# A change to a kernel

A Trainium2 kernel in Tile. Each change is traced through the code before it is run; then its result is given, and at the end why.

## The inputs

From the reference program:

~~~python
D_MODEL = 1024
BATCH = 1
SEQ = 256
DEPTH = 2
CHUNK = 64
Q_BLOCK = 128
P_DIM = 256
MLA_HEADS = 8
MLA_NOPE = 64
MLA_ROPE = 32
MLA_V = 64
Q_LORA = 256
KV_LORA = 256
ROPE_BASE = 10000.0
SB_HEADS = 8
SB_DIM = 64
FOX_HEADS = 16
FOX_DIM = 64
D_FF = ((-(-8 * D_MODEL // 3)) + 255) // 256 * 256
DEEPNORM_ALPHA = (2.0 * DEPTH) ** 0.25
DEEPNORM_BETA = (8.0 * DEPTH) ** -0.25
N_EVEN = (DEPTH + 1) // 2
N_ODD = DEPTH // 2
IN_A = Q_LORA + KV_LORA + MLA_ROPE
IN_B = 3 * SB_HEADS * SB_DIM
IN_C = 3 * FOX_HEADS * FOX_DIM + FOX_HEADS
MIX_A = MLA_HEADS * MLA_V + SB_HEADS * SB_DIM
MIX_C = FOX_HEADS * FOX_DIM
DEPTH_2 = 1
D_MIX = D_MODEL
RET_HEADS = 4
RET_DK = 128
RET_DV = 128
RET_CHUNK = 128
NSA_HEADS = 8
NSA_KV_GROUPS = 2
NSA_HPG = NSA_HEADS // NSA_KV_GROUPS
NSA_DH = 64
CMP_LEN = 32
CMP_STRIDE = 16
CMP_HID = 256
SEL_BLOCK = 64
SEL_TOPN = 16
WINDOW = 512
FORCED_SCORE = 1e9
ROPE_THETA = 10000.0
PEER_HEADS = 8
PEER_NKEYS = 128
PEER_TOPK = 16
PEER_DQ = 256
def setup_inputs(seed=0):
    out = dict(first_inputs(seed))
    for name, value in second_inputs(seed + 1).items():
        if name != "x":
            out[name + "_2"] = value
    return out
def setup_inputs(seed=0):
    import zlib
    import numpy as np
    out = dict(_drawn_inputs(seed))
    spreads = {}
    factors = {'a_q_norm': 8.0,
     'a_kv_norm': 8.0,
     'ple_b_gate': 8.0,
     'b_ada_2': 3.448,
     'g_norm_mix_2': 8.0,
     'pe_cmp_k_2': 8.0,
     'pe_cmp_v_2': 8.0,
     'w_cmp_k1_2': 3.569,
     'b_cmp_k1_2': 8.0,
     'w_cmp_k2_2': 3.546,
     'b_cmp_v1_2': 40.966,
     'g_norm_ffn_2': 7.647,
     'g_norm_final_2': 7.789}
    for name, (base, spread) in spreads.items():
        noise = np.random.default_rng([zlib.crc32(name.encode()), seed]).standard_normal(out[name].shape)
        drawn = base * np.exp(spread * noise) if base else spread * noise
        out[name] = __import__('jax').numpy.asarray(drawn.astype(out[name].dtype))
    for name, factor in factors.items():
        out[name] = (out[name] * factor).astype(out[name].dtype)
    return out
~~~

## The kernel

This version passes the check below. Parts that the changes do not touch are left out, as marked.

~~~python
import math
from contextlib import ExitStack
import numpy as np
import concourse.bass as bass
import concourse.tile as tile
from concourse import mybir
F32 = mybir.dt.float32
F32R = mybir.dt.float32r
BF = mybir.dt.bfloat16
U32 = mybir.dt.uint32
AF = mybir.ActivationFunctionType
ALU = mybir.AluOpType
# ... lines 13 to 18 left out
D = 1024
# ... lines 20 to 33 left out
ROWS = ["ln1g0", "ln1b0", "ln2g0", "ln2b0", "pleb0", "ln1g1", "ln1b1", "ln2g1", "ln2b1", "pleb1",
# ... lines 35 to 118 left out
def prep(z):
# ... lines 120 to 151 left out
    for l in range(2):
# ... lines 153 to 155 left out
        ch = np.zeros((2, 6, 128, 2048), np.float32)
# ... lines 157 to 168 left out
    sp = np.split(w, np.cumsum([512, 512, 512, 512, 512, 128, 128, 128, 128, 128, 128]), axis=1)
# ... lines 170 to 183 left out
    dn = z["peer_down_2"][0].reshape(64, 2, 128, 8, 128).transpose(0, 4, 1, 3, 2)
# ... lines 185 to 193 left out
        for nm in ("ln1", "ln2"):
# ... lines 195 to 205 left out
    rows = np.zeros((len(ROWS), D), np.float32)
    for l in range(2):
        for nm in ("ln1", "ln2"):
# ... lines 209 to 221 left out
def build(tc, nc, I, out, dbg=None):
    P = 128
    es = ExitStack()
    cp = es.enter_context(tc.tile_pool(name="cp", bufs=1))
    wp = es.enter_context(tc.tile_pool(name="wp", bufs=1))
    xp = es.enter_context(tc.tile_pool(name="xp", bufs=2))
    sp = es.enter_context(tc.tile_pool(name="sp", bufs=4))
    ps = es.enter_context(tc.tile_pool(name="ps", bufs=4, space=PSUM))
    dr = es.enter_context(tc.tile_pool(name="dr", bufs=1, space=DRAM))
    cnt = [0]
    def nm(s):
        cnt[0] += 1
        return f"{s}_{cnt[0]}"
# ... lines 235 to 242 left out
    def C(k, rows=P):
# ... lines 244 to 254 left out
    modT = cp.tile([P, 4, 8], F32, name="modT")
    def raw(src, n):
        r = wp.tile([P, 2048], F32, tag="wr", name=nm("wr"), bufs=4)
        nc.sync.dma_start(r[:, :n], src)
        return r
    def load(src, n, part, lo_eng=None, before=None, behind=None):
# ... lines 261 to 267 left out
        parts = []
        for o in range(0, n, part):
            hi = wp.tile([P, 1024], F32R, tag="wh", name=nm("wh"), bufs=4)
            lo = wp.tile([P, 1024], F32R, tag="wl", name=nm("wl"), bufs=4)
            eng = dve if lo_eng is None else lo_eng[(o // part) % len(lo_eng)]
            i = act.copy(hi[:, :part], r[:, o:o + part])
            j = eng.tensor_sub(lo[:, :part], r[:, o:o + part], hi[:, :part].bitcast(F32))
            if behind:
                first = behind.pop(0) if isinstance(behind, list) else behind
# ... lines 277 to 297 left out
    def after(inst, prev):
        if prev is not None:
            tc.add_manual_dep(inst.ins, prev.ins.name,
                              mybir.DependencyInfo(mybir.DependencyClass.NoSync, mybir.DependencyReason.DATA),
                              reason="order")
    def mm(o, l, r, start, stop):
        pe.matmul(o, l, r, start=start, stop=stop)
# ... lines 305 to 307 left out
        mm(o, lh, rh, start=first, stop=False)
        mm(o, lh, rl, start=False, stop=False)
        mm(o, ll, rh, start=False, stop=last)
# ... lines 311 to 314 left out
        if dbg is not None and key in dbg:
# ... lines 316 to 331 left out
    def token_major(T, srcs, widths_kc, n, cb, K=8, hook=None, tail=0, before=None, lo_eng=None, behind=None,
                    between=None):
        banks = [acc(), acc()]
        last = []
        k = 0
        for src, kc in zip(srcs, widths_kc):
            for h, l in load(src, kc * n, 2 * n, lo_eng, None if k else before, behind):
                for kk in range(2):
# ... lines 340 to 344 left out
                    else:
                        for tt in range(2):
                            mm3(banks[tt][:, :n], *T(k, tt), h[:, s], l[:, s], k == 0, k == K - 1)
                    k += 1
        for tt in range(2):
            if tt and between:
                between()
            for k, h, l in last:
                mm3(banks[tt][:, :n], *T(k, tt), h, l, k == 0, k == K - 1)
            cb(tt, banks[tt])
    def group8(T, name, n, cb, hook=None, before=None, **how):
        token_major(TX(T), [I[name][0], I[name][1]], [4, 4], n, cb, hook=hook, before=before, **how)
    def feat_pair(T, src=None, bank=None, w=None, by_k=False, between=None):
        b = (bank or acc)()
        w = w or load(src, 2048, 1024)
        for a, k in [(a, k) for k in range(8) for a in range(2)] if by_k else [(a, k) for a in range(2) for k in range(8)]:
            if between and (a, k) == (1, 0):
                between()
# ... lines 363 to 367 left out
    def rstd_of(var, eps, scale, shape, prev=None):
        r = sp.tile(shape, F32, tag="rstd", name=nm("rstd"))
        after(act.activation(r, var, AF.Sqrt, bias=eps, scale=scale), prev)
        dve.reciprocal(r, r)
        return r
    def transposed(src, g=None, b=None, between=None):
        T = T_tiles(range(4))
        ms = [mt().rearrange("p (k t) -> p k t", k=2) for _ in range(4)]
        for tt in range(2):
            if tt and between:
                between()
            for j in range(4):
                for kk in range(2):
                    tr(ms[j][:, kk, tsl(tt)], src[:, tt, tsl(2 * j + kk)])
        if g is None:
            for j in range(4):
                T["last"] = put_hl(*T[j], ms[j])
            return T
        for j0 in (0, 2):
            ts = []
            for j in (j0, j0 + 1):
                t = sp.tile([P, 2, 256], F32, tag="tT", name=nm("tT"), bufs=2)
                for kk in range(2):
                    gc, bc = g[:, 2 * j + kk:2 * j + kk + 1], b[:, 2 * j + kk:2 * j + kk + 1]
                    if j % 2:
                        act.activation(t[:, kk], ms[j][:, kk], AF.Identity, scale=gc, bias=bc)
                    else:
                        dve.tensor_scalar(t[:, kk], ms[j][:, kk], gc, bc, op0=ALU.mult, op1=ALU.add)
                        if j == 0:
                            put_hl(T[j][0][:, kk], T[j][1][:, kk], t[:, kk])
                ts.append(t)
            for j, t in zip((j0, j0 + 1), ts):
                if j:
                    T["last"] = put_hl(*T[j], t)
        return T
    def halves_T(src, g=None, b=None):
        T = T_tiles(range(4))
        ms = []
        def half(tt):
            if not ms:
                ms.extend(mt().rearrange("p (k t) -> p k t", k=2) for _ in range(4))
            for j in range(4):
                for kk in range(2):
                    tr(ms[j][:, kk, tsl(tt)], src[:, tt, tsl(2 * j + kk)])
            for j in range(4):
# ... lines 413 to 419 stand in the diff
                            act.activation(t[:, kk], ms[j][:, kk, tsl(tt)], AF.Identity, scale=gc, bias=bc)
                        else:
                            dve.tensor_scalar(t[:, kk], ms[j][:, kk, tsl(tt)], gc, bc, op0=ALU.mult, op1=ALU.add)
                T["last", tt] = T["last"] = put_hl(h, l, t)
        return T, half
    normed = [None] * 3
    def norm_rows(key):
        return row(key[:3] + "g" + key[3]), row(key[:3] + "b" + key[3])
    def layer_norm(r, grow, brow, between=None):
        parts = (slice(0, 384), slice(384, 768))
        rest = slice(768, D)
        for tt in range(2):
            st = sp.tile([P, 2, 6], F32, tag="st", name=nm("st"), bufs=2)
            mv = sp.tile([P, 3], F32, tag="mv", name=nm("mv"))
# ... lines 434 to 438 left out
            i = act.activation(r[:, tt, rest], r[:, tt, rest], AF.Identity, scale=rs, bias=mv[:, 2:3])
            pool_.tensor_mul(r[:, tt, rest], r[:, tt, rest], grow[:, rest])
            pool_.tensor_add(r[:, tt, rest], r[:, tt, rest], brow[:, rest])
            for s in parts:
                dve.scalar_tensor_tensor(r[:, tt, s], r[:, tt, s], mv[:, 0:1], grow[:, s], op0=ALU.subtract, op1=ALU.mult)
            for s in parts:
# ... lines 445 to 448 left out
        return transposed(r, between=between) if between else None
    def halves(T, name, cb, hook=None, behind=None, between=None):
        for half in range(2):
            token_major(TX(T), [I[name][2 * half], I[name][2 * half + 1]], [4, 4], 512,
                        lambda tt, b, half=half: cb(tt, half, b), hook=None if half else hook,
                        tail=TAIL if half or between else 0, behind=None if half else behind,
                        between=None if half else between)
    def new_x():
        return xp.tile([P, 2, D], F32, tag="x", name=nm("x"))
    def residual(x, r):
# ... lines 459 to 470 stand in the diff
    def PT_tile():
        return Z["ap"].tile([P, 384], F32, tag="PT", name=nm("PT"), bufs=4)
    def transposeP(pt):
        outs = []
        for j in range(2):
            m = mt()
            for b in range(3):
                tr(m[:, tsl(b)], pt[:, j, tsl(b)])
            t = PT_tile()
            if j == 0:
                act.copy(t, m[:, :384])
            else:
# ... lines 483 to 490 stand in the diff
            mx = sp.tile([P, 2], F32, tag="mx", name=nm("mx"))
            dve.reduce_max(mx[:, 0:1], banks[j][:, 0:128], axis=AX.X)
            dve.reduce_max(mx[:, 1:2], banks[j][:, 128:384], axis=AX.X)
            dve.tensor_scalar(mx, mx, -scale, None, op0=ALU.mult)
            for c, s in ((0, slice(0, 128)), (1, slice(128, 384))):
                act.activation(pt[:, j, s], banks[j][:, s], AF.Exp, bias=mx[:, c:c + 1], scale=scale,
                                     accum_out=sm[:, c, j:j + 1])
        dve.reciprocal(sm, sm)
        if gate is not None:
            dve.tensor_mul(sm, sm, gate)
        for j in range(2):
            dve.tensor_scalar(pt[:, j, :128], pt[:, j, :128], sm[:, 0, j:j + 1], None, op0=ALU.mult)
            dve.tensor_scalar(pt[:, j, 128:], pt[:, j, 128:], sm[:, 1, j:j + 1], None, op0=ALU.mult)
        return pt
    def pv(o, PT, v, start=True, stop=True):
        for j in range(2):
            r = o[j * 64:(j + 1) * 64]
            mm(r[:, 0:256], v(0, j), PT[j][:, 0:256], start=start, stop=False)
            mm(r[:, 128:256], v(1, j), PT[j][:, 256:384], start=False, stop=stop)
# ... lines 510 to 512 left out
    def act_set(i, prev=None):
        prev = prev or act.last
        inst = act.add_instruction(mybir.InstLoadActFuncSet(
            name=nc.get_next_instruction_name(), act_func_set_id=i, engine=mybir.EngineType.Activation, ins=[], outs=[]))
        after(inst, prev)
        return inst
    def bmask(pool, k):
        m = pool.tile([P, P], BF, name=nm("mask"))
# ... lines 521 to 523 left out
    def ada_adds(prev):
        while ada["adds"]:
            after(dve.tensor_add(*ada["adds"].pop(0)), prev)
    def ada_chunk(i):
        g, k2 = divmod(i, 4)
        r = raw(I["ada"][i], 2048)
# ... lines 530 to 532 left out
        for kk in range(2):
            k = 2 * k2 + kk
            w = r[:, kk * D:(kk + 1) * D]
            if k == 0:
                after(dve.tensor_scalar(a, w, sc[:, 0:1], None, op0=ALU.mult), ada["gate"])
            else:
                after(dve.scalar_tensor_tensor(a, w, sc[:, k:k + 1], a, op0=ALU.mult, op1=ALU.add), ada["gate"])
        if k2 == 3:
            if g in (0, 3):
                ada_sum(g, a)
            else:
                ada["late"].append((g, a))
    def ada_sum(g, a):
        br = row("bga1" if g == 2 else "bga2") if g in (2, 5) else None
        for hh in range(2):
            m = acc()
            if br is not None:
                mm(m, C("ones"), a[:, csl(hh)], start=True, stop=True)
                ada["adds"].append((ga[:, g // 3, csl(hh)], m, br[:, csl(hh)]))
            else:
                for q in range(4):
                    mm(m[:, q:q + 1], a[:, tsl(hh * 4 + q)], C("ones")[:, 0:1], start=True, stop=True)
                bo = VEC["bada"][0] + g * 8 + hh * 4
                dve.tensor_add(modT[:, {0: 0, 1: 1, 3: 2, 4: 3}[g], hh * 4:(hh + 1) * 4],
                                     m[:, 0:4], vec[:, bo:bo + 4])
# ... lines 558 to 570 left out
    last_ada = []
# ... lines 572 to 578 left out
        (h, lo), (wh, wl) = ple["x"], ple["w"]
        for tt in range(2):
# ... lines 581 to 584 left out
    def ffn_ple(x, l, ada_ids, gb):
        with tc.tile_pool(name=f"ff{l}", bufs=1) as fp:
# ... lines 587 to 589 left out
            T = layer_norm(x, *gb, lambda: ple_proj(0))
# ... lines 591 to 617 left out
            T, half_T = halves_T(r)
            half_T(0)
            ada_sum(*late)
            br = row(f"pleb{l}")
            r2 = new_x()
            mark = ple["mark"] = {}
# ... lines 624 to 646 left out
    T = T_tiles(range(4))
# ... lines 648 to 661 left out
    with tc.tile_pool(name="a0", bufs=1) as hp:
# ... lines 663 to 674 left out
        with tc.tile_pool(name="a0p", bufs=1) as pp0:
# ... lines 676 to 707 left out
                t = pp0.tile([P, 2, 256], F32, tag="tT", name=nm("tT"), bufs=2)
# ... lines 709 to 723 left out
            group8(T, "a_g0", 352, cb0, before=load_x_T,
                   hook={2: lambda: (load_x_T(2), load_x_T(3)), 4: constants_0})
# ... lines 726 to 752 left out
        with tc.tile_pool(name="a0a", bufs=2) as ap:
# ... lines 754 to 827 left out
    T, half_T = halves_T(x)
    mark = ple["mark"]
    with tc.tile_pool(name="a1", bufs=1) as hp:
        load_con(hp, "con1")
        mcaus = bmask(hp, "causal")
# ... lines 833 to 838 left out
        def cbf0(tt, b):
            t = sp.tile([P, 3, 16], F32, tag="lft", name=nm("lft"))
            dve.tensor_add(t[:, 0], b[:, 0:16], bfr[:, 0:16])
            act.activation(t[:, 1], t[:, 0], AF.Abs)
            act.activation(t[:, 1], t[:, 1], AF.Exp, scale=-1.0)
# ... lines 844 to 847 left out
            act.copy(vf[:, tt, 0:384], b[:, 16:400])
        def cbf(o, n):
            def f(tt, b):
                act.copy(vf[:, tt, o:o + n], b[:, :n])
            return f
        half_T(0)
        def rest_T():
            ada_sum(*ada["late"].pop(0))
            half_T(1)
            ada_adds(T["last"])
        group8(T, "c_g0", 400, cbf0, tail=8, between=rest_T,
               behind=[(None, mark["x", 0])] * 2 + [(None, mark["b", 1]), (None, mark["x", 1])])
        group8(T, "c_g1", 384, cbf(384, 384))
        m = mt()[:32]
        mm(m[:, 0:256], lf[:, 0], C("cumu"), start=True, stop=False)
        mm(m[:, 128:256], lf[:, 1], C("cumu")[:, :128], start=False, stop=True)
# ... lines 864 to 869 left out
        def proj(j):
            b = feat_pair(T, I["c_qk"][j])
            qk = hp.tile([66, 2, 2, 256], F32, tag="qk", name=nm("qk"), bufs=2)
            for a in range(2):
                o, i = qk[0:64, a].rearrange("p s t -> p (s t)"), b[a * 64:(a + 1) * 64]
                if a == 0:
                    act.copy(o, i)
# ... lines 877 to 880 left out
        def fox_logits(j):
            qk = QK.pop(j)
            PS[j] = softmax_pair(lambda a: qk[:, a, 0], lambda a: qk[:, a, 1], 0.125, mcaus)
# ... lines 884 to 890 left out
        for j in range(7):
            if j < 6:
                proj(j + 2)
            else:
                group8(T, "c_g2", 256, cbf(768, 256))
            PT = transposeP(PS.pop(j))
            fox_logits(j + 1)
            fox_pv(j, PT)
        r = new_x()
        gb = norm_rows("ln11")
        ple_half(1, 0)
        halves(oT, "c_out", residual(x, r),
# ... lines 903 to 908 stand in the diff
    with tc.tile_pool(name="a2", bufs=1) as hp:
        Z["ap"] = hp
        load_con(hp, "conM")
        mcaus = bmask(hp, "causal2")
        for i, g in ((0, "gmix"), (1, "gffn")):
            dve.scalar_tensor_tensor(am[:, i], modT[:, 2 * i + 1], 1.0, V(g), op0=ALU.add, op1=ALU.mult)
        mark = ple["mark"]
        T, half_T = halves_T(ple["xn"], am[:, 0], modT[:, 0])
        half_T(0)
        def rope_tm(b, nh, d, cc, s_):
            A = hp.tile([P, 512], F32, tag="ropeA", name=nm("rA"), bufs=2)[:, :nh * d].rearrange("p (h d) -> p h d", h=nh)
# ... lines 920 to 922 left out
            dve.tensor_mul(A, bv, cc[:, None, :].to_broadcast([P, nh, d]))
            dve.tensor_mul(Bt[:, :, :hd], bv[:, :, hd:], s_[:, None, :hd].to_broadcast([P, nh, hd]))
            dve.tensor_mul(Bt[:, :, hd:], bv[:, :, :hd], s_[:, None, hd:].to_broadcast([P, nh, hd]))
            return A, Bt
# ... lines 927 to 929 left out
        gate = hp.tile([P, 2, 24], F32, name="gate")
        nqr = hp.tile([P, 2, 512], F32, tag="m4b", name="nqr")
        sg = hp.tile([P, 2, 512], F32, name="sg")
        rqk = [hp.tile([P, 2, 512], F32, tag=f"rqk{i}", name=f"rqk{i}") for i in range(2)]
        rv = hp.tile([P, 2, 512], F32, name="rv")
        def cbm0(tt, b):
            A, Bt = rope_tm(b, 6, 64, ctab("nsac", tt), ctab("nsas", tt))
            for d in range(2):
                pool_.tensor_add(kvc[:, 0, tt, :, d], A[:, 0:2], Bt[:, 0:2])
            pool_.tensor_add(ksw[:, tt].rearrange("p a (g d) -> p (a g) d", g=2), A[:, 2:6], Bt[:, 2:6])
        def cbm1(tt, b):
            for d in range(2):
                act.copy(kvc[:, 1, tt, :, d], b[:, 0:128].rearrange("p (g d) -> p g d", g=2))
            act.copy(vsw[:, tt].rearrange("p a n -> p (a n)"), b[:, 128:384])
            act.activation(gate[:, tt], b[:, 384:408], AF.Sigmoid)
        def cbm2(tt, b):
            A, Bt = rope_tm(b, 8, 64, ctab("nsac", tt), ctab("nsas", tt))
            pool_.tensor_add(nqr[:, tt].rearrange("p (h d) -> p h d", h=8), A, Bt)
        def cbm3(tt, b):
            act.activation(sg[:, tt], b, AF.Silu)
        def cbrope(dst):
            def f(tt, b):
                A, Bt = rope_tm(b, 4, 128, ctab("retc", tt), ctab("rets", tt))
                pool_.tensor_add(dst[:, tt].rearrange("p (h d) -> p h d", h=4), A, Bt)
            return f
        def cbv(tt, b):
            act.copy(rv[:, tt], b)
        def tr4(dst, srcs):
# ... lines 958 to 960 left out
            act.copy(dst, m[:, :len(srcs) * 128])
# ... lines 962 to 991 left out
        def hidden_sum(n):
            four = hp.tile([P, 256], F32, tag="hid4", name=nm("hid4"))
            act.copy(four, HID[n])
            b = mt()[:32, :256]
            mm(b, C("fold"), four, start=True, stop=True)
            hid = hp.tile([32, 256], F32, tag="hid", name=nm("hid"))
            dve.tensor_add(hid, b, mrow[:32, 256 * (n + 1):256 * (n + 2)])
            act.activation(hid, hid, AF.Gelu_apprx_tanh)
            HID[n] = hid
        HT = {}
        def compressed_T(n):
            hid = HID[n]
            hidT = hp.tile([P, 2, 128], F32, tag="hidT", name=nm("hidT"))
            m = mt()
            for a in range(2):
                pe.transpose(m[:, a * 32:(a + 1) * 32], hid[:, tsl(a)], C("ident")[:32, :32])
            for a in range(2):
                act.copy(hidT[:, a].rearrange("p (g j n) -> p g j n", g=2, j=4),
                               m[:, a * 32:(a + 1) * 32].rearrange("p (g n) -> p g n", g=2)[:, :, None, :].to_broadcast([P, 2, 4, 16]))
            HT[n] = hidT
        def compressed(n):
            hidT = HT[n]
            w2 = hp.tile([P, 2, 64], F32, tag="cw2", name=nm("cw2"))
            nc.sync.dma_start(w2.rearrange("p a n -> p (a n)"), I["cw2" + "kv"[n]])
            m = mt()
            if n == 0:
                for g in range(2):
                    for k in range(2):
                        mm(m[g * 64:(g + 1) * 64, :128], w2[:, k], hidT[:, k], start=(k == 0), stop=(k == 1))
                for j in range(4):
                    dve.tensor_mul(kcb[:, j], m[:, :128], C("cblk")[:, tsl(j)])
            else:
                for k in range(2):
                    mm(m[:, :64], hidT[:, k], w2[:, k], start=(k == 0), stop=(k == 1))
                for j in range(4):
                    for g in range(2):
                        dve.tensor_scalar(vcb[:, j, g * 64:(g + 1) * 64], m[:, :64],
                                                C("csel")[:, 4 * g + j:4 * g + j + 1], None, op0=ALU.mult)
        gv = gate.rearrange("p t (g j c) -> p t g j c", g=2, c=3)
        CS = {}
        def cmp_logits(tt):
            m = mt()[:, :128]
            for j in range(4):
                mm(m, nqT[:, j, tsl(tt)], kcb[:, j], start=(j == 0), stop=(j == 3))
            s = hp.tile([P, 8, 16], F32, tag="cs", name=nm("cs"), bufs=2)
            dve.tensor_add(s, m.rearrange("p (h n) -> p h n", h=8),
                                 C("cmask")[:, None, tt * 16:(tt + 1) * 16].to_broadcast([P, 8, 16]))
            mx = sp.tile([P, 8], F32, tag="cmx", name=nm("cmx"))
            dve.reduce_max(mx, s, axis=AX.X)
            dve.tensor_scalar(mx, mx, -1e20, None, op0=ALU.max)
            dve.tensor_sub(s, s, mx[:, :, None].to_broadcast([P, 8, 16]))
            act.activation(s, s, AF.Exp, scale=0.125)
            sm = sp.tile([P, 8], F32, tag="csm", name=nm("csm"))
# ... lines 1045 to 1048 left out
            dve.tensor_mul(smv, smv, gv[:, tt, :, :, 0])
            dve.tensor_mul(s, s, sm[:, :, None].to_broadcast([P, 8, 16]))
            CS[tt] = s
        def cmp_T():
            m = mt()
            for tt in range(2):
                tr(m[:, tsl(tt)], CS[tt].rearrange("p h n -> p (h n)"))
            act.copy(pcT, m[:, :256])
        oT = T_tiles(range(2), hp)
        PS, OB = {}, {}
# ... lines 1059 to 1065 stand in the diff
                OB[j] = acc()[:, :256]
            pv(OB[j], PT, lambda kb, a: vsw[:, kb, br, a * 64:(a + 1) * 64], start=br == 0, stop=False)
            if br == 1:
                mm(OB[j], vcb[:, j], pcT, start=False, stop=True)
                finish_pair(oT, j, OB.pop(j))
        rT = []
        y = None
        py = []
        def ret_T(i):
            rT.append(hp.tile([P, 4, 256], F32, tag=f"m4{'ab'[i]}", name=nm("rT")))
            for j2 in range(2):
                tr4(rT[i][:, 2 * j2:2 * j2 + 2].rearrange("p a t -> p (a t)"),
                    [rqk[i][:, tt, tsl(2 * j2 + a)] for a in range(2) for tt in range(2)])
        RS = {}
        def ret_scores(h_):
            m = mt()
            mm(m[:, 0:256], rT[1][:, h_, :128], rT[0][:, h_], start=True, stop=True)
            mm(m[:, 256:384], rT[1][:, h_, 128:], rT[0][:, h_, 128:], start=True, stop=True)
# ... lines 1084 to 1090 left out
        def ret_pv(h_):
            s, t = tsl(h_), RS.pop(h_)
            mm(py[0][:, s], t[:, 0:128], rv[:, 0, s], start=True, stop=True)
            mm(py[1][:, s], t[:, 128:256], rv[:, 0, s], start=True, stop=False)
            mm(py[1][:, s], t[:, 256:384], rv[:, 1, s], start=False, stop=True)
        def ret_norm():
            y = hp.tile([P, 2, 512], F32, tag="rqk0", name="y")
            for tt in range(2):
                st = sp.tile([P, 4, 6], F32, tag="rst", name=nm("rst"), bufs=2)
                mv = sp.tile([P, 4, 2], F32, tag="rmv", name=nm("rmv"), bufs=2)
# ... lines 1101 to 1115 left out
                        tr(m[:, tsl(2 * a + tt)], y[:, tt, tsl(2 * j2 + a)])
                put_hl(*oT[2 + j2], m.rearrange("p (a t) -> p a t", a=2))
        group8(T, "m_g0", 384, cbm0, tail=8, between=lambda: half_T(1),
               behind=[(None, mark["x", 0]), (None, mark["n", 0]), (None, mark["b", 1]), (None, mark["x", 1])])
        group8(T, "m_g1", 408, cbm1)
        blocks(0)
# ... lines 1122 to 1138 stand in the diff
                if extra:
                    extra()
                if u < 7:
                    nsa_logits(u + 1)
                nsa_pv(u, PT)
            return f
        def first():
            compressed(1)
            PT = transposeP(PS.pop(0))
            cmp_logits(0)
# ... lines 1149 to 1155 stand in the diff
            return lambda: [ret_scores(h) for h in hs]
        group8(T, "m_g6", 512, cbm3, hook={2: scores(0, 1), 4: step(6), 6: scores(2, 3)})
        py += [acc(), acc()]
        for h_ in range(4):
            ret_pv(h_)
        y = ret_norm()
        step(7)()
        xm = new_x()
        act_set(3)
        def cbo(tt, half, b):
            t = hp.tile([P, 512], F32, tag="ropeA", name=nm("mo"), bufs=2)
            mark["b", tt] = dve.tensor_mul(t, b, ga[:, 0, csl(half)])
            mark["x", tt] = dve.tensor_add(xm[:, tt, csl(half)], t, x[:, tt, csl(half)])
            square_sum(xm, tt, half)
            if half:
# ... lines 1171 to 1184 stand in the diff
    def block():
# ... lines 1186 to 1208 stand in the diff
            make(eng)
    def down_steps():
        e, b = nxt[0], acc()
        nxt[0] += 1
        A = store[e] = keep()
        for a in range(2):
            h, l = made.pop(0)
            for k in range(8):
                xh, xl = T[k // 2]
                mm3(b[:, a * 256:(a + 1) * 256], h[:, tsl(k)], l[:, tsl(k)], xh[:, k % 2], xl[:, k % 2], k == 0, k == 7)
                if k == 7:
                    freed.append(now[0])
                    if a:
                        act.activation(A, b, AF.Gelu_apprx_tanh)
                yield
    run = [None, 0]
    def fill(n, eng, lag):
        now[0] += 1
        feed(eng, lag)
        for _ in range(n):
            if run[1] == 0:
                if nxt[0] == NST:
# ... lines 1231 to 1234 left out
    def more_down():
        e, w = nxt[0], load(I["dn"][nxt[0]], 2048, 1024)
        nxt[0] += 1
        A = store[e] = block()
        act.activation(A, feat_pair(T, bank=mt, w=w), AF.Gelu_apprx_tanh)
    Gd = dr.tile([16, P, P, 16], F32, name="Gd")
    dve.on = True
    with tc.tile_pool(name="rp", bufs=1) as rp:
# ... lines 1243 to 1249 stand in the diff
        iu = block().bitcast(U32).rearrange("p (a h s k) -> p a h s k", a=2, h=8, s=2)
        slotw = rp.tile([P, P], F32, name="slotw")
        slotb = rp.tile([P, 2, P, 4], BF, name="slotb")
        slotp = rp.tile([P, P, 3, 4], BF, name="slotp")
        iota1 = rp.tile([P, P], BF, name="iota1")
        iota4 = rp.tile([P, 16, 4], BF, name="iota4")
        oh2 = xp.tile([P, 2, 16, 128], BF, tag="x", name="oh2")
        cand = xp.tile([P, 8, 112], F32, tag="row", name="cand", bufs=2)
        L2 = xp.tile([P, 2, 8, P], BF, tag="row", name="L2", bufs=2)
        def top16(rows):
            for v, vout, iout in rows:
                dve.max(vout[:, 0:8], v)
            for v, vout, iout in rows:
                dve.max_index(iout[:, 0:8], vout[:, 0:8], v)
            for v, vout, iout in rows:
                dve.match_replace(v, vout[:, 0:8], v, -3e38)
            for v, vout, iout in rows:
                dve.max(vout[:, 8:16], v)
            for v, vout, iout in rows:
                dve.max_index(iout[:, 8:16], vout[:, 8:16], v)
        def query(c, w):
            q = block()
            act.copy(q, feat_pair(T, w=w, by_k=c == 0))
            return q.rearrange("p (a t) -> p a t", a=2)
        def scores(c, q):
            m = mt()
            for tt in range(2):
                for p_ in range(2):
                    mm(m[:, tsl(tt * 2 + p_)], q[:, p_, tsl(tt)], sk[c // 2][:, tsl(2 * (c % 2) + p_)], start=True, stop=True)
            S = block()
            act.copy(S, m)
            return S.rearrange("p (a b n) -> p a b n", a=2, b=2)
        def key_rows(c, S):
            return [(S[:, tt, p_], vals[:, tt, c, p_], iu[:, tt, c, p_]) for tt in range(2) for p_ in range(2)]
        def pair_rows(tt, c, n=1):
            v, o = vals[:, tt, c:c + n], cand[:, c:c + n]
            dve.tensor_add(o[:, :, 0:64].rearrange("p h (a b) -> p h a b", a=4),
                           v[:, :, 0, 0:4, None].to_broadcast([P, n, 4, 16]),
                           v[:, :, 1, None, :].to_broadcast([P, n, 4, 16]))
            dve.tensor_add(o[:, :, 64:112].rearrange("p h (a b) -> p h a b", a=12),
                           v[:, :, 0, 4:16, None].to_broadcast([P, n, 12, 4]),
# ... lines 1291 to 1297 stand in the diff
            dve.tensor_sub(w, tv, tv[:, :, 0:1].to_broadcast([P, 8, 16]))
            act.activation(w, w, AF.Exp)
            ab_ = block().bitcast(U32).rearrange("p (a n) -> p a n", a=4)
            abf = rp.tile([P, 5, 128], BF, tag="abf", name=nm("abf"))
            j = tj.rearrange("p h k -> p (h k)")
# ... lines 1303 to 1310 left out
            dve.tensor_mul(abf[:, 1::2], abf[:, 1::2], far[:, None, :].to_broadcast([P, 2, 128]))
            dve.tensor_add(abf[:, 0:4:2], abf[:, 0:4:2], abf[:, 1::2])
            fill(6, dve, 1)
            ohs = []
            for p_ in range(2):
                oh = oh2[:, p_]
# ... lines 1317 to 1325 stand in the diff
            dve.reduce_sum(sm, w, axis=AX.X)
            dve.reciprocal(sm, sm)
            dve.tensor_mul(w, w, sm[:, :, None].to_broadcast([P, 8, 16]))
            for n in (8, 4, 2):
                for oh in ohs:
                    dve.tensor_add(oh[:, 0:n], oh[:, 0:n], oh[:, n:2 * n])
                fill(4, dve, 1)
            for p_, oh in enumerate(ohs):
                dve.tensor_add(ev[:, p_].rearrange("p h k -> p (h k)"), oh[:, 0], oh[:, 1])
            return ev
        def slots_T(tt, ev):
# ... lines 1337 to 1339 left out
            act.copy(slotw, m[:, 256:384])
            act.copy(slotb, m[:, :256].rearrange("p (a t) -> p a t", a=2)[:, :, :, None].to_broadcast([P, 2, P, 4]))
            four = [P, P, 4]
            rest = ev[:, 0].rearrange("p h k -> p (h k)")
            dve.tensor_copy(slotp[:, :, 0], slotw[:, :, None].to_broadcast(four))
            dve.tensor_sub(rest, slotw, slotp[:, :, 0, 0])
            dve.tensor_copy(slotp[:, :, 1], rest[:, :, None].to_broadcast(four))
            dve.tensor_sub(slotp[:, :, 2], rest[:, :, None].to_broadcast(four), slotp[:, :, 1])
        def gen_chunk(ch):
            stg = rp.tile([P, P, 16], F32, tag="stg", name=nm("stg"), bufs=2)
            for q8 in range(2):
                t = (ch % 8) * 16 + q8 * 8
                L = L2[:, q8]
                R = rp.tile([P, 8, P], BF, tag="R", name=nm("R"), bufs=2)
                for i, o in ((0, L), (1, R)):
                    dve.tensor_tensor(o.rearrange("p t (n d) -> p t n d", d=4),
                                      iota1.rearrange("p (n d) -> p n d", d=4)[:, None].to_broadcast([P, 8, 32, 4]),
                                      slotb[:, i, t:t + 8][:, :, None, :].to_broadcast([P, 8, 32, 4]), op=ALU.is_equal)
                for q4 in range(2):
                    q = slice(4 * q4, 4 * q4 + 4)
                    Lw = rp.tile([P, 4, 3, P], BF, tag="Lw", name=nm("Lw"), bufs=2)
                    dve.tensor_mul(Lw.rearrange("p t j (n d) -> p t j n d", d=4),
                                   L[:, q].rearrange("p t (n d) -> p t n d", d=4)[:, :, None].to_broadcast([P, 4, 3, 32, 4]),
                                   slotp[:, t + 4 * q4:t + 4 * q4 + 4][:, :, :, None, :].to_broadcast([P, 4, 3, 32, 4]))
                    m = mt()
                    for i in range(4):
                        for j in range(3):
                            mm(m[:, tsl(i)], R[:, 4 * q4 + i], Lw[:, i, j], start=j == 0, stop=j == 2)
                    o = 8 * q8 + 4 * q4
# ... lines 1369 to 1376 stand in the diff
            freed.extend([now[0]] * 2)
            if c == 0:
                dve.tensor_copy(iota1, C("iota"))
                dve.tensor_copy(iota4, C("iota")[:, 0:16, None].to_broadcast([P, 16, 4]))
            else:
                Ss[c - 1] = scores(c - 1, qs.pop(c - 1))
            feed(pool_, 0)
            if c:
                top16(key_rows(c - 1, Ss.pop(c - 1)) + (pair_rows(0, c - 2) if c > 1 else []))
        fill(16, pool_, 0)
        S7 = scores(7, qs.pop(7))
# ... lines 1388 to 1390 left out
        for tt in range(2):
# ... lines 1392 to 1398 left out
            ev = slots(tt)
            if tt:
                Ax = xp.tile([P, 4, 512], F32, tag="x", name="Ax")
                spare.extend(Ax[:, i] for i in range(4))
            fill(14, dve, 1)
# ... lines 1404 to 1409 stand in the diff
    dve.on = False
    dve.on = False
    for _ in range(2):
        more_down()
    mp_ = es.enter_context(tc.tile_pool(name="mp", bufs=2))
# ... lines 1415 to 1454 stand in the diff
            square_sum(xf, tt, half)
        ss = sp.tile([P, 1], F32, tag="ss", name=nm("ss"))
        dve.tensor_add(ss, sqs[:, tt, 0:1], sqs[:, tt, 1:2])
        rs = rstd_of(ss, eps6, 1.0 / D, [P, 1])
        for half in range(2):
            s = csl(half)
            dve.tensor_mul(xg[:, tt, s], xf[:, tt, s], gfin[:, s])
            if half:
                act.activation(xg[:, tt, s], xg[:, tt, s], AF.Copy, scale=rs)
# ... lines 1464 to 1478 left out
~~~

## The check

Each version is built for the chip and then run in the instruction-level simulator with its race detector on. The run must end, and the outputs must be finite and agree with the reference within bounds. A version can fail by a data race, a semaphore race, a deadlock, NaN or inf, wrong values, a read of memory that it has not written, or a refusal by the build. The simulator fills memory that was never written with NaN and refuses most reads of bytes that still belong to an earlier tile. Tile gives a tile its slot at its first write; tiles of one tag take their slots in the order in which the code first writes them, while other ready work may be reordered; a deadlock over slots is found when the kernel is built.

## Change 1, to the kernel above

~~~diff
--- before.py
+++ after.py
@@ -413,7 +413,9 @@
                 h, l = (o[:, :, tsl(tt)] for o in T[j])
                 t = ms[j][:, :, tsl(tt)]
                 if g is not None:
-                    t = sp.tile([P, 2, 128], F32, tag="tH", name=nm("tH"), bufs=4)
+                    if j % 2 == 0:
+                        tt2 = sp.tile([P, 2, 256], F32, tag="tT", name=nm("tT"), bufs=2)
+                    t = tt2[:, j % 2].rearrange("p (k t) -> p k t", k=2)
                     for kk in range(2):
                         gc, bc = g[:, 2 * j + kk:2 * j + kk + 1], b[:, 2 * j + kk:2 * j + kk + 1]
                         if kk:
@@ -459,12 +461,19 @@
         def cb(tt, half, b):
             dve.scalar_tensor_tensor(r[:, tt, csl(half)], x[:, tt, csl(half)], ROOT2, b, op0=ALU.mult, op1=ALU.add)
         return cb
-    def logits(q, k, mask):
+    def logits(q, k, mask, rows=128):
         banks = [mt(), mt()]
-        for qs, n in ((0, 128), (128, 256)):
-            for j in range(2):
-                mm(banks[j][:, qs:qs + n], q(j)[:, qs:qs + 128], k(j)[:, :n], start=qs == 0, stop=False)
+        parts = ((0, 128), (128, 256))
+        def product(j, qs, n):
+            mm(banks[j][:, qs:qs + n], q(j)[:, qs:qs + 128], k(j)[:, :n], start=qs == 0, stop=False)
+        if rows == 64:
+            for qs, n in parts:
+                for j in range(2):
+                    product(j, qs, n)
         for j in range(2):
+            if rows != 64:
+                for qs, n in parts:
+                    product(j, qs, n)
             for o in (0, 256):
                 mm(banks[j][:, o:o + 128], identb, mask, start=False, stop=o > 0)
         return banks
@@ -483,8 +492,8 @@
                 dve.tensor_copy(t, m[:, :384])
             outs.append(t)
         return outs
-    def softmax_pair(q, k, scale, mask, gate=None):
-        banks = logits(q, k, mask)
+    def softmax_pair(q, k, scale, mask, gate=None, rows=128):
+        banks = logits(q, k, mask, rows)
         pt = Z["ap"].tile([P, 2, 384], F32, tag="P", name=nm("P"), bufs=2)
         sm = sp.tile([P, 2, 2], F32, tag="sm", name=nm("sm"))
         for j in range(2):
@@ -903,6 +912,24 @@
                hook={5: lambda: PS.update(t=transposeP(PS.pop(7))), 7: lambda: (fox_pv(7, PS.pop("t")), act_set(3))})
     x = ffn_ple(r, 1, list(range(12, 24)), gb)
     layers.close()
+    NST = 28
+    order = [("pq", c, a) for c in range(8) for a in range(2)] + [("dn", e, a) for e in range(NST) for a in range(2)]
+    raws, made, freed, now = {}, [], [], [0]
+    def fetch(n):
+        for key, e, a in order[:2 * n]:
+            if (key, e) not in raws:
+                raws[key, e] = raw(I[key][e], 2048)
+    def make(eng, first=None):
+        fetch(2)
+        key, e, a = order.pop(0)
+        r = raws[key, e][:, a * 1024:(a + 1) * 1024]
+        if a:
+            raws.pop((key, e))
+        hi = wp.tile([P, 1024], F32R, tag="wh", name=nm("wh"), bufs=4)
+        lo = wp.tile([P, 1024], F32R, tag="wl", name=nm("wl"), bufs=4)
+        act.copy(hi, r)
+        after(eng.tensor_sub(lo, r, hi.bitcast(F32)), first)
+        made.append((hi, lo))
     am = cp.tile([P, 2, 8], F32, name="am")
     def ctab(k, tt):
         return C(k).rearrange("p (t d) -> p t d", t=2)[:, tt]
@@ -1059,7 +1086,7 @@
         def nsa_logits(u):
             j, br = divmod(u, 2)
             PS[u] = softmax_pair(lambda a: nqT[a * 64:(a + 1) * 64, j], lambda a: kswT[a * 64:(a + 1) * 64, br], 0.125,
-                                 mcaus, gate=gv[:, :, :, j, 1 + br])
+                                 mcaus, gate=gv[:, :, :, j, 1 + br], rows=64)
         def nsa_pv(u, PT):
             j, br = divmod(u, 2)
             if br == 0:
@@ -1122,17 +1149,15 @@
         group8(T, "m_g2", 512, cbm2)
         hidden(0)
         blocks(1)
-        hidden_sum(0)
         tr4(kswT.rearrange("p a t -> p (a t)"), [ksw[:, tt, a] for a in range(2) for tt in range(2)])
         for j2 in range(2):
             tr4(nqT[:, 2 * j2:2 * j2 + 2].rearrange("p a t -> p (a t)"),
                 [nqr[:, tt, tsl(2 * j2 + a)] for a in range(2) for tt in range(2)])
+        hidden_sum(0)
         hidden(1)
-        compressed_T(0)
         nsa_logits(0)
         hidden_sum(1)
-        compressed(0)
-        compressed_T(1)
+        compressed_T(0)
         def step(u, extra=None):
             def f():
                 PT = transposeP(PS.pop(u))
@@ -1149,7 +1174,7 @@
             cmp_logits(1)
             nsa_logits(1)
             nsa_pv(0, PT)
-        group8(T, "m_g3", 512, cbrope(rqk[0]), hook={2: first, 6: step(1, cmp_T)})
+        group8(T, "m_g3", 512, cbrope(rqk[0]), hook={1: lambda: (compressed(0), compressed_T(1)), 2: first, 6: step(1, cmp_T)})
         group8(T, "m_g4", 512, cbrope(rqk[1]), hook={2: step(2), 4: lambda: ret_T(0), 6: step(3)})
         group8(T, "m_g5", 512, cbv, hook={2: step(4), 4: lambda: ret_T(1), 6: step(5)})
         def scores(*hs):
@@ -1171,14 +1196,12 @@
                 mark["n", tt], _ = rms_rows(xm, x, tt)
         halves(oT, "m_out", cbo, hook={4: lambda: ret_out(y)})
     dump("x4", xm)
-    T, half_T = halves_T(x, am[:, 1], modT[:, 2])
+    for first in (mark["x", 0], mark["n", 0]):
+        make(dve, first)
+    T = transposed(x, am[:, 1], modT[:, 2], between=lambda: ada_sum(5, last_ada[0]))
     x = xm
-    half_T(0)
-    ada_sum(5, last_ada[0])
-    half_T(1)
-    ada_adds(T["last"])
     pp = es.enter_context(tc.tile_pool(name="pp", bufs=1))
-    NE, NA, NST = 64, 24, 28
+    NE, NA = 64, 24
     store = {}
     nxt = [0]
     spare = []
@@ -1186,23 +1209,6 @@
         return pp.tile([P, 512], F32, tag="A", name=nm("A"), bufs=NA)
     def keep():
         return spare.pop(0) if spare else block()
-    order = [("pq", c, a) for c in range(8) for a in range(2)] + [("dn", e, a) for e in range(NST) for a in range(2)]
-    raws, made, freed, now = {}, [], [], [0]
-    def fetch(n):
-        for key, e, a in order[:2 * n]:
-            if (key, e) not in raws:
-                raws[key, e] = raw(I[key][e], 2048)
-    def make(eng, first=None):
-        fetch(2)
-        key, e, a = order.pop(0)
-        r = raws[key, e][:, a * 1024:(a + 1) * 1024]
-        if a:
-            raws.pop((key, e))
-        hi = wp.tile([P, 1024], F32R, tag="wh", name=nm("wh"), bufs=4)
-        lo = wp.tile([P, 1024], F32R, tag="wl", name=nm("wl"), bufs=4)
-        act.copy(hi, r)
-        after(eng.tensor_sub(lo, r, hi.bitcast(F32)), first)
-        made.append((hi, lo))
     def feed(eng, lag):
         while order and freed and freed[0] <= now[0] - lag:
             freed.pop(0)
@@ -1243,7 +1249,7 @@
         sk = [block() for _ in range(4)]
         for i, s in enumerate(sk):
             nc.sync.dma_start(s, I["sk"][:, csl(i)])
-        idx = rp.tile([P, 2, 8, 2, 16], BF, name="idxf")
+        idx = rp.tile([P, 2, 16, 8, 4], BF, name="idxf")
         vals = block().rearrange("p (a h s k) -> p a h s k", a=2, h=8, s=2)
         tv = rp.tile([P, 8, 16], F32, name="tv")
         tj = rp.tile([P, 8, 16], U32, name="tj")
@@ -1291,7 +1297,8 @@
                            v[:, :, 1, None, 0:4].to_broadcast([P, n, 12, 4]))
             return [(cand[:, i], tv[:, i], tj[:, i]) for i in range(c, c + n)]
         def slots(tt):
-            dve.tensor_copy(idx[:, tt], iu[:, tt])
+            for p_ in range(2):
+                act.copy(idx[:, p_], iu[:, tt, :, p_].rearrange("p h r -> p r h")[:, :, :, None].to_broadcast([P, 16, 8, 4]))
             ev = block()[:, 0:384].rearrange("p (a h k) -> p a h k", a=3, h=8)
             w = ev[:, 2]
             fill(8, dve, 1)
@@ -1317,9 +1324,8 @@
                 dve.tensor_tensor(oh.rearrange("p r (a b) -> p r a b", b=4),
                                   abf[:, 2 * p_].rearrange("p (a b) -> p a b", b=4)[:, None].to_broadcast([P, 16, 32, 4]),
                                   iota4[:, :, None, :].to_broadcast([P, 16, 32, 4]), op=ALU.is_equal)
-                oh4 = oh.rearrange("p r (h k) -> p r h k", h=8)
-                ix = idx[:, tt, :, p_].rearrange("p h r -> p r h")
-                dve.tensor_mul(oh4, oh4, ix[:, :, :, None].to_broadcast([P, 16, 8, 16]))
+                oh4 = oh.rearrange("p r (h k d) -> p (r h) k d", h=8, d=4)
+                dve.tensor_mul(oh4, oh4, idx[:, p_].rearrange("p r h d -> p (r h) d")[:, :, None].to_broadcast([P, 128, 4, 4]))
                 ohs.append(oh)
                 fill(9, dve, 1)
             sm = sp.tile([P, 8], F32, tag="psm", name=nm("psm"))
@@ -1369,8 +1375,10 @@
                     act.copy(stg[:, :, o:o + 4], m.rearrange("p (t e) -> p e t", t=4))
                     fill(4 if q4 else 3, dve, 2)
             nc.sync.dma_start(Gd[ch], stg)
-        for first in (mark["x", 0], mark["n", 0], mark["n", 1], T["last"]):
-            make(dve, first)
+            if ch >= 14:
+                act.copy(Gl[:, ch - 14], stg[:, 0:8])
+        for _ in range(2):
+            make(dve, T["last"])
         qs, Ss = {}, {}
         for c in range(8):
             qs[c] = query(c, [made.pop(0), made.pop(0)])
@@ -1404,6 +1412,8 @@
             slots_T(tt, ev)
             fill(10, dve, 1)
             for ch in range(8):
+                if tt and ch == 6:
+                    Gl = sp.tile([P, 2, 256], F32, tag="tT", name="Gl", bufs=2)[:, 0].rearrange("p (c e t) -> p c e t", c=2, e=8)
                 gen_chunk(8 * tt + ch)
         while nxt[0] < NST or run[1]:
             fill(1, dve, 0)
@@ -1415,40 +1425,38 @@
     upb = [[acc(), acc()], [acc(), acc()]]
     G = None
     gfin = row("gfin")
-    tails = []
     def up(e, ph, pl, u, a, tt, half):
         mm3(upb[tt][half], ph[:, a, tsl(tt)], pl[:, a, tsl(tt)], u[a][0][:, csl(half)], u[a][1][:, csl(half)],
             e == 0 and a == 0, e == NE - 1 and a == 1)
     for e in range(NE):
         if e % 4 == 0:
             G = mp_.tile([P, 16, 8, 16], F32, tag="sg", name=nm("G"), bufs=3)
-            nc.sync.dma_start(G, Gd[:, :, 2 * e:2 * e + 8, :].rearrange("c p e t -> p c e t"))
+            c0 = 16 if e else 14
+            nc.sync.dma_start(G[:, :c0], Gd[:c0, :, 2 * e:2 * e + 8, :].rearrange("c p e t -> p c e t"))
         if nxt[0] < NE and nxt[0] <= e + 1:
             more_down()
         A = store.pop(e)
         pt = mp_.tile([P, 2, 256], F32, tag="pt", name=nm("pt"))
         for a in range(2):
-            dve.tensor_mul(pt[:, a].rearrange("p (c t) -> p c t", c=16),
-                                 A[:, a * 256:(a + 1) * 256].rearrange("p (c t) -> p c t", c=16),
-                                 G[:, :, (2 * e + a) % 8, :])
+            for c in ((slice(0, 16),) if e >= 4 else (slice(0, 14), slice(14, 16))):
+                dve.tensor_mul(pt[:, a].rearrange("p (c t) -> p c t", c=16)[:, c],
+                               A[:, a * 256:(a + 1) * 256].rearrange("p (c t) -> p c t", c=16)[:, c],
+                               Gl[:, :, (2 * e + a) % 8] if c.start else G[:, c, (2 * e + a) % 8])
         ph = mp_.tile([P, 2, 256], F32R, tag="ph", name=nm("ph"))
         pl = mp_.tile([P, 2, 256], F32R, tag="pl", name=nm("pl"))
         put_hl(ph, pl, pt)
         u = load(I["up"][e], 2048, 1024)
-        if e < NE - 2:
+        if e < NE - 1:
             for a in range(2):
                 for tt in range(2):
                     for half in range(2):
                         up(e, ph, pl, u, a, tt, half)
-        else:
-            tails.append((e, ph, pl, u))
     act_set(3)
     xf, xg = new_x(), new_x()
     for tt in range(2):
         for half in range(2):
-            for pair in tails:
-                for a in range(2):
-                    up(*pair, a, tt, half)
+            for a in range(2):
+                up(e, ph, pl, u, a, tt, half)
             s = csl(half)
             dve.tensor_mul(xf[:, tt, s], upb[tt][half], ga[:, 1, s])
             dve.tensor_add(xf[:, tt, s], xf[:, tt, s], x[:, tt, s])
~~~

### Trace

1. The diff, in order.
 - `halves_T`: tag `tH` (4 bufs of [P,2,128]) gives way to halves of a `tT` tile [P,2,256].
 - `logits`/`softmax_pair`: argument `rows`; matmul order over two PSUM banks.
 - `NST`, `order`, `raws`, `fetch`, `make`: moved before the a2 pool (tags `wr`, `wh`, `wl`).
 - `nsa_logits`: passes `rows=64`.
 - `hidden_sum(0)`, `compressed_T(0)`, `compressed(0)`, `compressed_T(1)`: moved later (tags `hid4`, `hid`, `hidT`, `cw2`); a new hook at 1.
 - After a2: two `make` calls, then `transposed(..., between=ada_sum(5))` replaces `half_T(0)`, `ada_sum`, `half_T(1)`, `ada_adds(T["last"])`.
 - `idx`: [P,2,16,8,4] BF, filled by ScalarE.
 - `Gl`: copies of chunks 14 and 15 in a `tT` tile; the G load is cut to 14 chunks at e=0.
 - `tails`: now only e=63.

2. `halves_T`. At j=0 `tt2` is made, and `tt2[:, 0]` is [P,256], viewed as [P,2,128]. j=1 takes `tt2[:, 1]`; j=2 makes the second tile, and j=3 uses its other half. Each half is written for kk=0,1 before `put_hl` reads it. Two slots serve this, since a third tile waits only on the `put_hl` reads of the first. Sound.

3. `logits`. Does a changed order damage an accumulation group? Bank j gets qs=0 with start=True (256... that width belongs to the second part; corrected: columns 0:128), then 128:384 with start=False, then masks at 0 and 256. Within one bank the sequence is the same on both paths. The Trainium skill's PSUM page says `first_mm` clears bits in its own bank only, and j=0 and j=1 use different banks. With `rows=64` the former interleaving is kept. Closed.

4. `hidden_sum` order. `hid` has no bufs argument, so it has one slot in a2. The second `hid` is now first written in `hidden_sum(1)`, while `compressed_T(0)`, which reads the first, is later in the code. Is there a cycle? The VectorE add into hid 1 waits for PE transposes of hid 0. Those need hid 0's Gelu, already earlier in the order, and an `mt` bank. The fold matmul of `hidden_sum(1)` precedes them on PE and needs only `four`, an ACT copy. `b` holds one bank until the add runs; the transposes need another, and the logits banks drain through their Exp reads. PE does not wait on the blocked add. The ACT copy to `hidT` may sit behind Gelu 1, but the transposes do not need that copy. No cycle appears on the printed lines.

5. Hook 1 on m_g3. `compressed(0)` reads `HT[0]`, then `compressed_T(1)` writes the single `hidT` slot after those matmuls. `first` at hook 2 runs `compressed(1)` and then `cmp_logits(0)`, which needs `kcb`, written at hook 1. The hook dispatch is in left-out lines; odd keys 5 and 7 already occur in the c_out hook. Ordered.

6. Early `make`. First trip: `order[:4]` covers pq0 and pq1, two raws. Second trip: pq0 a=1, pq1, pq2 a=0, so a third raw; `wr` has four slots. Two more `make` calls after T bring `made` to four pairs against four `wh`/`wl` slots, and no `load` stands between. `query(0, ...)` pops two. `make` is defined before its use, and `mark["x", 0]` and `mark["n", 0]` were set in the m_out callback. Fine.

7. The removed block around `ada_sum(5, ...)`. For g=5, `br = row("bga2")`, so each hh runs the `ones` matmul into m and then `ada["adds"].append((ga[:, g // 3, csl(hh)], m, br[:, csl(hh)]))`. That only queues a tuple; g // 3 = 1, so the targets are `ga[:, 1, 0:512]` and `ga[:, 1, 512:1024]`. The instruction itself is emitted in `ada_adds`: `after(dve.tensor_add(*ada["adds"].pop(0)), prev)`. The old code called `ada_adds(T["last"])` right after. The new code calls `transposed(..., between=lambda: ada_sum(5, last_ada[0]))`.

8. Does something else drain the queue? `transposed` calls `between()`, `tr`, `put_hl`, `act.activation` and `dve.tensor_scalar`; none pops `ada["adds"]`. The printed drain in `rest_T` runs in layer 1, before this `ada_sum(5)` puts its entries in. No printed line after the a2 pool calls `ada_adds`. In the old version the queue was empty after its call, so the left-out later lines had nothing to drain; they cannot be seen, and no printed line supplies the missing call.

9. Who reads the bytes? At the end, `dve.tensor_mul(xf[:, tt, s], upb[tt][half], ga[:, 1, s])` for tt=0, half=0 reads `ga[:, 1, 0:512]`. `cbo` touches only `ga[:, 0]`, which g=2 filled. So `ga[:, 1]` has no printed writer, on every schedule. An order edge cannot help, because the add is never issued.

10. `idx`. `iu[:, tt, :, p_]` is [P,8,16], reordered to [P,16,8] and broadcast to [P,16,8,4], the shape of `idx[:, p_]`. Indices below 128 are exact in bf16, and ScalarE may read and write SBUF. `oh4` merges r (stride 128) with h (stride 16) into 128 steps of 16: consistent. `idx` grows by 1 KiB, while the 4 KiB that `tH` gives back go to the two `tT` slots.

11. `Gl`. [P,256] views as c=2, e=8, t=16. It is created at tt=1, ch=6, before `gen_chunk(14)`; that copies `stg[:, 0:8]`, [P,8,16]. For e<4 the slot (2e+a)%8 runs 0 to 7, inside those experts. `slice(14,16).start` is 14, so `Gl` is taken; start 0 takes `G`. Columns 14:16 of G are unloaded only at e=0 and are not read until another tile replaces it. No later `tT` tile is printed.

12. `tails`. e=0 to 62 go in the loop, and e=63 follows with stop at a=1 for each of the four banks. Correct counts.

13. Weighing. The moved compression steps, `idx` and `Gl` hold up. The lost `ada_adds` leaves `ga[:, 1]` unwritten, and the final gating reads it on every schedule. Since the simulator fills such memory with NaN, NaN in the output is the sibling symptom, but the read of never-written memory comes first. The remaining doubt is an unseen line that drains the queue.

Verdict before the run: it reads memory that it has not written, or goes out of bounds (chance of passing: 10 in 100).

### Result

The version read memory that it had not written, or went out of bounds.

~~~text
RuntimeError: Attempt to read data for sbuf tensor ga_77 (id: 9) accessed memory that's uninitialized
~~~

## Trying a fix

Steps 7 to 9 found this fault. The message's `ga_77` is the `ga` tile whose `ga[:, 1]` half lost its writer; id 9 adds nothing. A repair must issue both queued adds after `ada_sum(5)`, best where `T["last"]` exists, as the old code did.

~~~diff
--- before.py
+++ after.py
@@ -1200,4 +1200,5 @@
         make(dve, first)
     T = transposed(x, am[:, 1], modT[:, 2], between=lambda: ada_sum(5, last_ada[0]))
+    ada_adds(T["last"])
     x = xm
     pp = es.enter_context(tc.tile_pool(name="pp", bufs=1))
~~~

`ada_sum(5)` queues two adds during `transposed`, and the restored call issues both before `upb` takes its four banks, so `ga[:, 1]` is written and its two PSUM banks are released. `T["last"]` is set on the path with `g`. No tile or byte is added. The remaining risk is a fault in `idx`, `Gl`, the early `make` calls or left-out lines that the first error hid; their printed shapes and counts agree. Chance of passing: 87 in 100.

The patched version passed the check.

The run confirms that the queued adds were the missing writers and that no second fault that the check finds stood behind them; the patched version was not run on a chip. The patch cures the fault: it issues both adds again. The call is the same text as in the old code, but `T["last"]` is now the last `put_hl` of `transposed`, where it was that of `half_T(1)`. It gives up nothing of the change. The other hunks passed together, and none was tested alone.

## Why change 1 failed

The deciding rule comes from the code: a queued tuple is not an instruction, and the add exists only once `ada_adds` pops it. Before the change, the call `ada_adds(T["last"])` after `half_T(1)` protected these lines.

A chip would be harmed too, by the code: the final gate would multiply by whatever bytes SBUF held there. Not run on a chip.

The trace in hindsight. The forecast of the trace was right. Steps 7 to 9 decided it, and they hold: step 7 showed that `ada_sum` with g=5 runs its matmuls but only queues its adds, step 8 searched the printed lines for another drain, and step 9 found the reader. Recounts agree: `idx` grows from 1024 to 2048 bytes per partition, `tH` returns 4 × 1024 bytes, which `tT` takes as 2 × 2048, and e=0 to 62 run inside the loop.

Step 8 rested partly on left-out lines that might have called `ada_adds`; the failing run settles that none drained the queue before the read. The reordered `hid` tiles of step 4 and the hook at 1 of step 5 also rested on left-out lines; the patched version keeps both, along with `Gl` and the new `idx`, and passed.

To carry over. When a rewrite replaces a block whose helpers queue deferred instructions, as `ada_sum` does for `ada["adds"]`, check that the call that empties the queue survives before the first reader of its targets.
